# A change to a kernel

A Trainium2 kernel in Tile. Each change is traced through the code before it is run; then its result is given, and at the end why.

## The inputs

From the reference program:

~~~python
D_MODEL = 1024
BATCH = 1
SEQ = 256
DEPTH = 2
N_A_LAYERS = DEPTH // 2
N_B_LAYERS = DEPTH - N_A_LAYERS
D_FF = 4 * D_MODEL
NORM_EPS = 1e-6
CHUNK = 128
SGU_WIDTH = D_MODEL
SGU_GROUPS = 8
SGU_GROUP_DIM = SGU_WIDTH // SGU_GROUPS
N_HEADS = 16
N_KV_HEADS = 4
HEADS_PER_GROUP = N_HEADS // N_KV_HEADS
HEAD_DIM = D_MODEL // N_HEADS
CMP_BLOCK = 32
CMP_STRIDE = 16
CMP_HIDDEN = 4 * HEAD_DIM
SEL_BLOCK = 64
N_SELECT = 16
WINDOW = 512
Q_BLOCK = 16
N_BRANCH = 3
FORCE_SCORE = 1e4
kernel_name = 'yoco_gmlp_nsa_hybrid'
_drawn_inputs = setup_inputs
def setup_inputs(seed: int = 0) -> dict:
    key = jax.random.key(seed)
    ks = jax.random.split(key, 32)
    f32 = jnp.float32
    D = D_MODEL
    n = lambda k, shape, s: jax.random.normal(k, shape, f32) * s
    HD = N_HEADS * HEAD_DIM
    return {
        'x': n(ks[0], (BATCH, SEQ, D), 1.0),
        'c': n(ks[1], (BATCH, D), 1.0),
        'ada_w': n(ks[2], (DEPTH, D, 6 * D), D ** -0.5),
        'ada_b': n(ks[3], (DEPTH, 6 * D), 0.05),
        'norm_g': 1.0 + n(ks[4], (DEPTH, 4, D), 0.1),
        'a_w_in': n(ks[5], (N_A_LAYERS, D, 2 * SGU_WIDTH), D ** -0.5),
        'a_ln_g': 1.0 + n(ks[6], (N_A_LAYERS, SGU_WIDTH), 0.1),
        'a_ln_b': n(ks[7], (N_A_LAYERS, SGU_WIDTH), 0.05),
        'a_w_s': n(ks[8], (N_A_LAYERS, SGU_GROUPS, CHUNK, CHUNK), CHUNK ** -0.5),
        'a_b_s': 1.0 + n(ks[9], (N_A_LAYERS, SGU_GROUPS, CHUNK), 0.1),
        'a_w_out': n(ks[10], (N_A_LAYERS, SGU_WIDTH, D), SGU_WIDTH ** -0.5),
        'kv_ada_w': n(ks[11], (D, 2 * D), D ** -0.5),
        'kv_ada_b': n(ks[12], (2 * D,), 0.05),
        'kv_norm_g': 1.0 + n(ks[13], (D,), 0.1),
        'kv_w': n(ks[14], (D, 2 * N_BRANCH * N_KV_HEADS * HEAD_DIM), D ** -0.5),
        'cmp_pos': n(ks[15], (2, CMP_BLOCK, HEAD_DIM), 0.5),
        'cmp_w1': n(ks[16], (2, CMP_BLOCK * HEAD_DIM, CMP_HIDDEN), (CMP_BLOCK * HEAD_DIM) ** -0.5),
        'cmp_b1': n(ks[17], (2, CMP_HIDDEN), 0.05),
        'cmp_w2': n(ks[18], (2, CMP_HIDDEN, HEAD_DIM), CMP_HIDDEN ** -0.5),
        'cmp_b2': n(ks[19], (2, HEAD_DIM), 0.05),
        'b_w_in': n(ks[20], (N_B_LAYERS, D, HD + N_BRANCH * N_HEADS), D ** -0.5),
        'b_w_out': n(ks[21], (N_B_LAYERS, HD, D), HD ** -0.5),
        'ff_w_in': n(ks[22], (DEPTH, D, D_FF), D ** -0.5),
        'ff_w_out': n(ks[23], (DEPTH, D_FF, D), D_FF ** -0.5),
    }
def setup_inputs(seed=0):
    import zlib
    import numpy as np
    out = dict(_drawn_inputs(seed))
    spreads = {}
    factors = {'a_ln_b': 3.981, 'cmp_b1': 6.759, 'cmp_b2': 3.673}
    for name, (base, spread) in spreads.items():
        noise = np.random.default_rng([zlib.crc32(name.encode()), seed]).standard_normal(out[name].shape)
        drawn = base * np.exp(spread * noise) if base else spread * noise
        out[name] = __import__('jax').numpy.asarray(drawn.astype(out[name].dtype))
    for name, factor in factors.items():
        out[name] = (out[name] * factor).astype(out[name].dtype)
    return out
~~~

## The kernel

This version passes the check below.

~~~python
from contextlib import ExitStack
import concourse.bass as bass
import concourse.tile as tile
from concourse import mybir
from concourse.masks import make_identity
from concourse._compat import with_exitstack
F32 = mybir.dt.float32
F32R = mybir.dt.float32r
AF = mybir.ActivationFunctionType
ALU = mybir.AluOpType
AX = mybir.AxisListType
PSUM = bass.MemoryType.PSUM
P = 128
D = 1024
KB = D // P
T = 256
FF = 4096
EPS = 1e-6
NEG = -1e30
RING = 7
LAG = 5
ADA_PE = {"sh10", "sc10", "g10", "sh20", "g11", "sh21", "sc21"}
RATES = (1.5, 0.75, 0.9, 0.3)
@with_exitstack
def trunk(ctx: ExitStack, tc: tile.TileContext, x, c, ada_w, ada_b, norm_g, a_w_in, a_ln_g, a_ln_b,
          a_w_s, a_b_s, a_w_out, kv_ada_w, kv_ada_b, kv_norm_g, kv_w, cmp_pos, cmp_w1, cmp_b1,
          cmp_w2, cmp_b2, b_w_in, b_w_out, ff_w_in, ff_w_out, out):
    nc = tc.nc
    cp = ctx.enter_context(tc.tile_pool(name="cp", bufs=1))
    rawp = ctx.enter_context(tc.tile_pool(name="rawp", bufs=6))
    wp = ctx.enter_context(tc.tile_pool(name="wp", bufs=RING))
    hp = ctx.enter_context(tc.tile_pool(name="hp", bufs=2))
    accp = ctx.enter_context(tc.tile_pool(name="accp", bufs=1))
    tp = ctx.enter_context(tc.tile_pool(name="tp", bufs=4))
    rp = ctx.enter_context(tc.tile_pool(name="rp", bufs=3))
    gp = ctx.enter_context(tc.tile_pool(name="gp", bufs=2))
    sp = ctx.enter_context(tc.tile_pool(name="sp", bufs=14))
    psY = ctx.enter_context(tc.tile_pool(name="psY", bufs=4, space=PSUM))
    psA = ctx.enter_context(tc.tile_pool(name="psA", bufs=2, space=PSUM))
    psT = ctx.enter_context(tc.tile_pool(name="psT", bufs=2, space=PSUM))
    def tmp(name, dt=F32, shape=(P, D)):
        return tp.tile(list(shape), dt, tag="tmp", name=name)
    def pt_tile(name, dt=F32):
        return psT.tile([P, 512], dt, tag="t", name=name)
    def y_tile(name):
        return psY.tile([P, 512], F32, tag="y", name=name)
    def half(hf):
        return slice(hf * 512, hf * 512 + 512)
    def blocks(ap):
        return ap.rearrange("p (k q) -> p k q", q=P)
    xs = [cp.tile([P, D], F32, tag=f"x{ck}", name=f"x{ck}") for ck in range(2)]
    rows = tmp("rows", shape=(P, 2, P))
    nc.scalar.dma_start(rows[112:120, 0, :], c.rearrange("b (k p) -> (b k) p", p=P))
    nc.scalar.dma_start(rows[0:64, 0, :], norm_g.rearrange("l j (k p) -> (l j k) p", p=P))
    nc.scalar.dma_start(rows[64:72, 0, :], kv_norm_g.rearrange("(k p) -> k p", p=P))
    nc.scalar.dma_start(rows[72:80, 0, :], a_b_s.rearrange("l g t -> (l g) t"))
    nc.scalar.dma_start(rows[80:112, 0, :], cmp_pos.rearrange("j (o q) d -> (j o) (q d)", q=2))
    nc.scalar.dma_start(rows[0:96, 1, :], ada_b.rearrange("l (k p) -> (l k) p", p=P))
    nc.scalar.dma_start(rows[96:112, 1, :], kv_ada_b.rearrange("(k p) -> k p", p=P))
    ident = cp.tile([P, P], F32, tag="ident", name="ident")
    make_identity(nc, ident)
    identr = cp.tile([P, P], F32R, tag="identr", name="identr")
    nc.vector.tensor_copy(identr, ident)
    ones = cp.tile([P, P], F32, tag="ones", name="ones")
    nc.gpsimd.memset(ones, 1.0)
    mhalf = cp.tile([P, 1], F32, tag="mhalf", name="mhalf")
    nc.gpsimd.memset(mhalf, -0.5)
    sel = cp.tile([P, 2, P], F32, tag="sel", name="sel")
    nc.gpsimd.memset(sel, 0.0)
    for q in range(4):
        nc.gpsimd.memset(sel[32 * q:32 * q + 1, q % 2, :], 1.0)
    maskn = cp.tile([P, 2, P], F32R, tag="maskn", name="maskn")
    mk = tmp("mk", shape=(P, 2, P))
    nc.gpsimd.memset(mk, 0.0)
    nc.gpsimd.affine_select(out=mk, in_=mk, compare_op=ALU.is_ge, fill=NEG, base=0,
                            pattern=[[0, 2], [-1, P]], channel_multiplier=1)
    nc.vector.tensor_copy(maskn, mk)
    cval = cp.tile([P, 2, 16], F32, tag="cval", name="cval")
    cneg = cp.tile([P, 2, 16], F32, tag="cneg", name="cneg")
    nc.gpsimd.memset(cval, 1.0)
    nc.gpsimd.memset(cneg, 0.0)
    for t_, fill in ((cval, 0.0), (cneg, NEG)):
        nc.gpsimd.affine_select(out=t_, in_=t_, compare_op=ALU.is_ge, fill=fill, base=-31,
                                pattern=[[P, 2], [-16, 16]], channel_multiplier=1)
    pt = pt_tile("pt_rows")
    nc.tensor.transpose(pt[:, 0:120], rows[:120, 0, :], ident[:120, :120])
    nc.tensor.transpose(pt[:, 128:240], rows[:112, 1, :], ident[:112, :112])
    cols = cp.tile([P, 120], F32, tag="cols", name="cols")
    nc.vector.tensor_copy(cols, pt[:, 0:120])
    bcols = cp.tile([P, 112], F32, tag="bcols", name="bcols")
    nc.vector.tensor_copy(bcols, pt[:, 128:240])
    def ngcol(i):
        return cols[:, i * 8:(i + 1) * 8]
    bscol = cols[:, 72:80]
    poscol = cols[:, 80:112]
    cact = cp.tile([P, KB], F32, tag="cact", name="cact")
    nc.scalar.activation(cact, cols[:, 112:120], AF.Exp, scale=-1.0)
    nc.vector.tensor_scalar(cact, cact, 1.0, None, ALU.add)
    nc.vector.reciprocal(cact, cact)
    nc.vector.tensor_tensor(cact, cact, cols[:, 112:120], ALU.mult)
    cact32 = cp.tile([P, KB, 32], F32, tag="cact32", name="cact32")
    nc.vector.tensor_copy(cact32, cact[:, :, None].to_broadcast([P, KB, 32]))
    modcol = {}
    modrow = {}
    def ada_vec(key, w_ap, b_ap, bcol, kind, ng, on_pe):
        def raw_tile(kb):
            raw = rawp.tile([P, D], F32, tag="raw", name=f"aw_{key}_{kb}")
            nc.sync.dma_start(raw, w_ap[kb * P:(kb + 1) * P, :])
            return raw
        if on_pe:
            pv = y_tile(f"pv_{key}")
            if kind == "row":
                br = tmp(f"br_{key}")
                nc.sync.dma_start(br[0:1, :], b_ap)
                for hf in range(2):
                    nc.tensor.matmul(pv[32 * hf:32 * hf + 32, :], ones[0:1, 0:32], br[0:1, half(hf)],
                                     start=True, stop=False)
            for kb in range(KB):
                raw = raw_tile(kb)
                for hf in range(2):
                    q = 32 * (2 * (kb % 2) + hf)
                    nc.tensor.matmul(pv[q:q + 32, :], cact32[:, kb, :], raw[:, half(hf)],
                                     start=(kb == 1 or (kb == 0 and kind != "row")), stop=(kb >= KB - 2))
                yield
            rb = rp.tile([P, 512], F32, tag="r", name=f"rb_{key}")
            nc.scalar.activation(rb, pv, AF.Copy)
        else:
            acc = accp.tile([P, D], F32, tag="acc", name=f"acc_{key}")
            if kind == "row":
                nc.gpsimd.memset(acc, 0.0)
                nc.sync.dma_start(acc[0:1, :], b_ap)
            for kb in range(KB):
                raw = raw_tile(kb)
                cs = cact[:, kb:kb + 1]
                if kb == 0 and kind != "row":
                    nc.vector.tensor_scalar(acc, raw, cs, None, ALU.mult)
                else:
                    nc.vector.scalar_tensor_tensor(acc, raw, cs, acc, ALU.mult, ALU.add)
                yield
        if kind == "row":
            def finish():
                ngb = tmp(f"ngb_{key}")
                nc.sync.dma_start(ngb, ng.partition_broadcast(P))
                g = gp.tile([P, D], F32, tag="g", name=f"g_{key}")
                for hf in range(2):
                    pg = pt_tile(f"pg_{key}_{hf}")
                    if on_pe:
                        nc.tensor.matmul(pg, sel[:, hf, :], rb, start=True, stop=True)
                    else:
                        nc.tensor.matmul(pg, ones, acc[:, half(hf)], start=True, stop=True)
                    nc.vector.tensor_tensor(g[:, half(hf)], pg, ngb[:, half(hf)], ALU.mult)
                return g
            modrow[key] = finish()
        else:
            col = cp.tile([P, KB], F32, tag=f"col_{key}", name=f"col_{key}")
            if on_pe:
                pc = pt_tile(f"pc_{key}")
                for j in range(4):
                    nc.tensor.transpose(pc[:, j * P:(j + 1) * P], rb[:, j * P:(j + 1) * P], ident)
                nc.vector.tensor_reduce(col.rearrange("p (h j) -> p h j", h=2),
                                        pc.rearrange("p (j a h r) -> p h j a r", j=4, a=2, h=2)[:, :, :, :, 0],
                                        AX.X, ALU.add)
            else:
                for hf in range(2):
                    pc = pt_tile(f"pc_{key}_{hf}")
                    for j in range(4):
                        kb = hf * 4 + j
                        nc.tensor.transpose(pc[:, j * P:(j + 1) * P], acc[:, kb * P:(kb + 1) * P], ident)
                    nc.vector.tensor_reduce(col[:, hf * 4:hf * 4 + 4], blocks(pc), AX.X, ALU.add)
            nc.vector.tensor_tensor(col, col, bcols[:, bcol:bcol + 8], ALU.add)
            if ng is not None:
                nc.vector.scalar_tensor_tensor(col, col, 1.0, ng, ALU.add, ALU.mult)
            modcol[key] = col
        yield
    def ada_layer(l, idx, name, kind, ng, on_pe):
        return ada_vec(f"{name}{l}", ada_w[l, :, idx * D:(idx + 1) * D], ada_b[l:l + 1, idx * D:(idx + 1) * D],
                       l * 48 + idx * 8, kind, ng, on_pe)
    bg = [
        ada_layer(0, 0, "sh1", "col", None, "sh10" in ADA_PE),
        ada_layer(0, 1, "sc1", "col", ngcol(0), "sc10" in ADA_PE),
        ada_layer(0, 2, "g1", "row", norm_g[0, 1, :], "g10" in ADA_PE),
        ada_layer(0, 3, "sh2", "col", None, "sh20" in ADA_PE),
        ada_layer(0, 4, "sc2", "col", ngcol(2), "sc20" in ADA_PE),
        ada_layer(0, 5, "g2", "row", norm_g[0, 3, :], "g20" in ADA_PE),
        ada_vec("kvsh", kv_ada_w[:, 0:D], None, 96, "col", None, "kvsh" in ADA_PE),
        ada_vec("kvsc", kv_ada_w[:, D:2 * D], None, 104, "col", ngcol(8), "kvsc" in ADA_PE),
        ada_layer(1, 0, "sh1", "col", None, "sh11" in ADA_PE),
        ada_layer(1, 1, "sc1", "col", ngcol(4), "sc11" in ADA_PE),
        ada_layer(1, 2, "g1", "row", norm_g[1, 1, :], "g11" in ADA_PE),
        ada_layer(1, 3, "sh2", "col", None, "sh21" in ADA_PE),
        ada_layer(1, 4, "sc2", "col", ngcol(6), "sc21" in ADA_PE),
        ada_layer(1, 5, "g2", "row", norm_g[1, 3, :], "g21" in ADA_PE),
    ]
    starts = [0] * 5 + [1] * 5 + [2] * 3 + [3]
    phase = [0]
    def bg_step():
        while bg and starts[-len(bg)] <= phase[0]:
            try:
                next(bg[0])
                return
            except StopIteration:
                bg.pop(0)
    def need(*keys):
        while any(k not in modcol and k not in modrow for k in keys):
            bg_step()
    def gate_row(key):
        need(key)
        return modrow[key]
    wcache = {}
    def weight(key, dst_src):
        if key in wcache:
            return wcache.pop(key)
        raw = rawp.tile([P, D], F32, tag="raw", name=f"w_{key}")
        n = dst_src(raw)
        hi = wp.tile([P, D], F32R, tag="hi", name=f"wh_{key}")
        lo = wp.tile([P, D], F32R, tag="lo", name=f"wl_{key}")
        nc.scalar.activation(hi[:, :n], raw[:, :n], AF.Copy)
        nc.vector.tensor_tensor(lo[:, :n], raw[:, :n], hi[:, :n].bitcast(F32), ALU.subtract)
        wcache[key] = (hi, lo)
        return hi, lo
    def w512(key, w_ap, s, n0):
        def load(raw):
            nc.sync.dma_start(raw.rearrange("p (k n) -> p k n", k=2),
                              w_ap[s * 2 * P:(s + 1) * 2 * P, n0:n0 + 512].rearrange("(k p) n -> p k n", p=P))
            return D
        return weight(key, load)
    def w1024(key, w_ap, kb):
        def load(raw):
            nc.sync.dma_start(raw, w_ap[kb * P:(kb + 1) * P, :])
            return D
        return weight(key, load)
    def mm3(ps, hh, hl, wh, wl, start, stop):
        nc.tensor.matmul(ps, hh, wh, start=start, stop=False)
        nc.tensor.matmul(ps, hh, wl, start=False, stop=False)
        nc.tensor.matmul(ps, hl, wh, start=False, stop=stop)
    def split_out(hi, lo, src):
        nc.scalar.activation(hi, src, AF.Copy)
        nc.vector.tensor_tensor(lo, src, hi.bitcast(F32), ALU.subtract)
    def small(name, n=1):
        return sp.tile([P, 16], F32, tag="small", name=name)[:, :n]
    def rms_rstd(srcs, name):
        v = small(f"ms_{name}", 2)
        for hf in range(2):
            junk = rp.tile([P, 512], F32, tag="r", name=f"junk_{name}_{hf}")
            nc.scalar.activation(junk, srcs[hf], AF.Square, scale=1.0 / 32.0, accum_out=v[:, hf:hf + 1])
        rs = small(f"rs_{name}")
        nc.gpsimd.tensor_scalar(rs, v[:, 0:1], v[:, 1:2], EPS, ALU.add, ALU.add)
        nc.gpsimd.tensor_tensor(rs, rs, mhalf, ALU.pow)
        return rs
    def hpair(name):
        return (hp.tile([P, KB, P], F32R, tag="hh", name=f"hh_{name}"),
                hp.tile([P, KB, P], F32R, tag="hl", name=f"hl_{name}"))
    def modulated(name, parts, sh, sc):
        need(sh, sc)
        hh, hl = hpair(name)
        h = tmp(f"h_{name}")
        for hf in range(2):
            for j in range(4):
                kb = hf * 4 + j
                nc.vector.tensor_scalar(h[:, kb * P:(kb + 1) * P], parts[hf][:, j * P:(j + 1) * P],
                                        modcol[sc][:, kb:kb + 1], modcol[sh][:, kb:kb + 1], ALU.mult, ALU.add)
            split_out(hh[:, hf * 4:hf * 4 + 4, :], hl[:, hf * 4:hf * 4 + 4, :], blocks(h[:, half(hf)]))
        return hh, hl
    def normed(ck, name):
        x_ = xs[ck]
        rs = rms_rstd([x_[:, half(0)], x_[:, half(1)]], f"x{name}")
        xh = tmp(f"xh_{name}")
        parts = []
        for hf in range(2):
            nc.vector.tensor_scalar(xh[:, half(hf)], x_[:, half(hf)], rs, None, ALU.mult)
            pt = pt_tile(f"ptx_{name}_{hf}")
            for j in range(4):
                kb = hf * 4 + j
                nc.tensor.transpose(pt[:, j * P:(j + 1) * P], xh[:, kb * P:(kb + 1) * P], ident)
            parts.append(pt)
        return parts
    def residual(ck, y, gkey, name):
        g = gate_row(gkey)
        t = tmp(f"res_{name}")
        for hf in range(2):
            nc.vector.tensor_tensor(t[:, half(hf)], y[hf], g[:, half(hf)], ALU.mult)
        rs = rms_rstd(y, f"y{name}")
        for hf in range(2):
            q = half(hf)
            nc.vector.scalar_tensor_tensor(xs[ck][:, q], t[:, q], rs, xs[ck][:, q], ALU.mult, ALU.add)
    def proj512(ck, name, w_ap, n0, pair):
        hh, hl = pair
        pa = psA.tile([P, 512], F32, tag="a", name=f"pa_{name}_{n0}_{ck}")
        for s in range(4):
            wh, wl = w512(f"{name}_{n0}_{s}", w_ap, s, n0)
            for j in range(2):
                kb = 2 * s + j
                q = slice(j * 512, j * 512 + 512)
                mm3(pa, hh[:, kb, :], hl[:, kb, :], wh[:, q], wl[:, q], kb == 0, kb == KB - 1)
            yield pa
    def acc1024(y, hh, hl, wh, wl, start, stop):
        for hf in range(2):
            q = slice(hf * 512, hf * 512 + 512)
            mm3(y[hf], hh, hl, wh[:, q], wl[:, q], start, stop)
    def transpose_split(src, hh, hl, name):
        pt = pt_tile(f"pts_{name}")
        for j in range(4):
            nc.tensor.transpose(pt[:, j * P:(j + 1) * P], src[:, j * P:(j + 1) * P], ident)
        split_out(hh, hl, pt.rearrange("p (k q) -> p k q", q=P))
    def feed_forward(ck, l):
        nm = f"ff{l}_{ck}"
        pair = modulated(nm, normed(ck, nm), f"sh2{l}", f"sc2{l}")
        y = [y_tile(f"y_{nm}_{hf}") for hf in range(2)]
        parts = {}
        def stage_in(fb):
            pa = None
            for pa in proj512(ck, f"fi{l}", ff_w_in[l], fb * 512, pair):
                yield
            r = rp.tile([P, 512], F32, tag="r", name=f"r_{nm}_{fb}")
            nc.scalar.activation(r, pa, AF.Relu)
            nc.scalar.activation(r, r, AF.Square)
            hh = rp.tile([P, 4, P], F32R, tag="rh", name=f"rh_{nm}_{fb}", bufs=4)
            hl = rp.tile([P, 4, P], F32R, tag="rl", name=f"rl_{nm}_{fb}", bufs=4)
            transpose_split(r, hh, hl, f"{nm}_{fb}")
            parts[fb] = (hh, hl)
        yield from stage_in(0)
        for fb in range(8):
            if fb < 7:
                yield from stage_in(fb + 1)
            hh, hl = parts.pop(fb)
            for j in range(4):
                kb = fb * 4 + j
                wh, wl = w1024(f"fo{l}_{kb}", ff_w_out[l], kb)
                acc1024(y, hh[:, j, :], hl[:, j, :], wh, wl, kb == 0, kb == 31)
                yield
        residual(ck, y, f"g2{l}", nm)
    sgu = {}
    def sgu_setup(pool):
        lng = pool.tile([P, D], F32, tag="lng", name="lng", bufs=1)
        lnb = pool.tile([P, D], F32, tag="lnb", name="lnb", bufs=1)
        ws = tmp("ws", shape=(P, 8, P))
        nc.sync.dma_start(ws, a_w_s[0].rearrange("g t s -> t g s"))
        nc.sync.dma_start(lng, a_ln_g[0, :].partition_broadcast(P))
        nc.sync.dma_start(lnb, a_ln_b[0, :].partition_broadcast(P))
        nc.gpsimd.affine_select(out=ws, in_=ws, compare_op=ALU.is_ge, fill=0.0, base=0,
                                pattern=[[0, 8], [-1, P]], channel_multiplier=1)
        wsT = pool.tile([P, 8, P], F32, tag="wsT", name="wsT", bufs=1)
        for hf in range(2):
            pt = pt_tile(f"ptws_{hf}")
            for j in range(4):
                nc.tensor.transpose(pt[:, j * P:(j + 1) * P], ws[:, hf * 4 + j, :], ident)
            nc.vector.tensor_copy(wsT[:, hf * 4:hf * 4 + 4, :], pt.rearrange("p (k q) -> p k q", q=P))
        sgu.update(lng=lng, lnb=lnb, wsT=wsT)
    def gmlp(ck, pool):
        nm = f"mix0_{ck}"
        pair = modulated(nm, normed(ck, nm), "sh10", "sc10")
        v = pool.tile([P, D], F32, tag="v", name=f"v_{ck}")
        u = pool.tile([P, D], F32, tag="u", name=f"u_{ck}")
        mix = None
        for b in (2, 3, 0, 1):
            pa = None
            for pa in proj512(ck, "ain", a_w_in[0], b * 512, pair):
                if ck == 0 and not sgu:
                    nc.sync.dma_start(xs[1], x[0, P:2 * P, :])
                    sgu_setup(sgu_pool)
                yield
            dst = v if b >= 2 else u
            q = slice((b % 2) * 512, (b % 2) * 512 + 512)
            nc.scalar.activation(dst[:, q], pa, AF.Gelu_apprx_tanh)
            if b == 3:
                st = small(f"st_{ck}", 12)
                for hf in range(2):
                    nc.vector.bn_stats(st[:, hf * 6:hf * 6 + 6], v[:, hf * 512:hf * 512 + 512])
                mv = small(f"mv_{ck}", 2)
                nc.vector.bn_aggr(mv, st)
                rs = small(f"rs_ln_{ck}")
                nc.gpsimd.tensor_scalar(rs, mv[:, 1:2], EPS, None, ALU.add)
                nc.gpsimd.tensor_tensor(rs, rs, mhalf, ALU.pow)
                nc.vector.tensor_scalar(v, v, mv[:, 0:1], rs, ALU.subtract, ALU.mult)
                nc.vector.tensor_tensor(v, v, sgu["lng"], ALU.mult)
                nc.vector.tensor_tensor(v, v, sgu["lnb"], ALU.add)
                mix = [y_tile(f"mix_{ck}_{hf}") for hf in range(2)]
                for g in range(8):
                    nc.tensor.matmul(mix[g // 4][:, (g % 4) * P:(g % 4 + 1) * P], sgu["wsT"][:, g, :],
                                     v[:, g * P:(g + 1) * P], start=True, stop=True)
        for g in range(8):
            q = slice(g * P, (g + 1) * P)
            nc.vector.scalar_tensor_tensor(u[:, q], mix[g // 4][:, (g % 4) * P:(g % 4 + 1) * P], bscol[:, g:g + 1], u[:, q], ALU.add, ALU.mult)
        hh, hl = hpair(f"ao_{ck}")
        for hf in range(2):
            transpose_split(u[:, hf * 512:hf * 512 + 512], hh[:, hf * 4:hf * 4 + 4, :],
                            hl[:, hf * 4:hf * 4 + 4, :], f"ao_{ck}_{hf}")
        sgu[f"h{ck}"] = (hh, hl)
    def gmlp_out(ck):
        hh, hl = sgu[f"h{ck}"]
        y = [y_tile(f"y_mix0_{ck}_{hf}") for hf in range(2)]
        for kb in range(KB):
            wh, wl = w1024(f"aout_{kb}", a_w_out[0], kb)
            acc1024(y, hh[:, kb, :], hl[:, kb, :], wh, wl, kb == 0, kb == KB - 1)
            yield
        residual(ck, y, "g10", f"mix0_{ck}")
    at = {}
    def nsa_setup(pool):
        at["kT"] = pool.tile([P, 4, 2, 2, T], F32R, tag="kT", name="kT", bufs=1)
        at["V"] = pool.tile([P, 2, 2, 256], F32, tag="V", name="V", bufs=1)
        at["kT2"] = pool.tile([P, 2, 4, P], F32, tag="kT2", name="kT2", bufs=1)
        at["kcH"] = pool.tile([P, 4, 16], F32R, tag="kcH", name="kcH", bufs=1)
        at["kcL"] = pool.tile([P, 4, 16], F32R, tag="kcL", name="kcL", bufs=1)
        at["gate"] = [pool.tile([P, 16, 3], F32, tag=f"gate{i}", name=f"gate{i}", bufs=1) for i in range(2)]
    def keys_values(ck, pair, pool):
        kT, V, kT2 = at["kT"], at["V"], at["kT2"]
        tok = slice(ck * P, (ck + 1) * P)
        for blk in (0, 1, 2):
            pa = None
            for pa in proj512(ck, "kv", kv_w, blk * 512, pair):
                yield
            if blk:
                br = blk - 1
                ke = tmp(f"ke_{ck}_{br}", F32R, (P, 2, 4, 2, 64))
                kp = pa[:, 0:256].rearrange("p (g d) -> p g d", d=64)
                for dup in range(2):
                    nc.scalar.activation(ke[:, 0, :, dup, :], kp, AF.Copy)
                for dup in range(2):
                    nc.vector.tensor_tensor(ke[:, 1, :, dup, :], kp, ke[:, 0, :, dup, :].bitcast(F32), ALU.subtract)
                nc.scalar.activation(V[:, ck, br, :], pa[:, 256:512], AF.Copy)
                for hl in range(2):
                    pt = pt_tile(f"ptk_{ck}_{br}_{hl}", F32R)
                    for g in range(4):
                        nc.tensor.transpose(pt[:, g * P:(g + 1) * P],
                                            ke[:, hl, g, :, :].rearrange("p a d -> p (a d)"), identr)
                    nc.scalar.activation(kT[:, :, hl, br, tok], blocks(pt), AF.Copy)
            else:
                kd = tmp(f"kd_{ck}", F32, (P, 8, 2, 64))
                kp = pa.rearrange("p (g d) -> p g d", d=64)
                nc.scalar.activation(kd[:, :, 0, :], kp, AF.Copy)
                nc.vector.tensor_copy(kd[:, :, 1, :], kp)
                for j in range(2):
                    pt = pt_tile(f"ptc_{ck}_{j}")
                    for g in range(4):
                        nc.tensor.transpose(pt[:, g * P:(g + 1) * P],
                                            kd[:, j * 4 + g, :, :].rearrange("p a d -> p (a d)"), ident)
                    pv = pt.rearrange("p (g q two) -> p g q two", g=4, two=2)
                    nc.scalar.activation(kT2[0:64, j, :, ck * 64:ck * 64 + 64], pv[0:64, :, :, 0], AF.Copy)
                    nc.vector.tensor_copy(kT2[64:128, j, :, ck * 64:ck * 64 + 64], pv[64:128, :, :, 1])
                if ck == 1:
                    compress(pool)
    def compress(pool):
        kT2 = at["kT2"]
        w2r = pool.tile([P, 2, 2, 64], F32, tag="w2r", name="w2r", bufs=1)
        nc.scalar.dma_start(w2r, cmp_w2.rearrange("j (k p) d -> p j k d", p=P))
        w2k = pool.tile([P, 2, 2, 64], F32, tag="w2k", name="w2k", bufs=1)
        for dup in range(2):
            nc.gpsimd.tensor_copy(w2k[:, :, dup, :], w2r[:, 0, :, :])
        b1 = rp.tile([1, 2, 256], F32, tag="r", name="b1")
        nc.scalar.dma_start(b1, cmp_b1[None, :, :])
        b2c = pool.tile([P, 1], F32, tag="b2c", name="b2c", bufs=1)
        for dup in range(2):
            nc.scalar.dma_start(b2c[dup * 64:dup * 64 + 64, :], cmp_b2[0, :].rearrange("(d o) -> d o", o=1))
        b2r = pool.tile([P, 64], F32, tag="b2r", name="b2r", bufs=1)
        nc.scalar.dma_start(b2r, cmp_b2[1, :].partition_broadcast(P))
        ph = psA.tile([P, 512], F32, tag="a", name="ph")
        for oh in range(2):
            blk = []
            for j in range(2):
                bt = rp.tile([P, 8, 4, 15], F32, tag="rl", name=f"blk_{j}_{oh}", bufs=4)
                for i in range(8):
                    o = oh * 8 + i
                    nc.vector.tensor_scalar(bt[:, i, :, :], kT2[:, j, :, o:o + 113:8],
                                            poscol[:, j * 16 + o:j * 16 + o + 1], None, ALU.add)
                blk.append(bt)
            for q in range(2):
                for j in range(2):
                    raw = rawp.tile([P, 4, 256], F32, tag="raw", name=f"w1_{j}_{oh}_{q}")
                    k0 = (oh * 2 + q) * 512
                    nc.sync.dma_start(raw, cmp_w1[j, k0:k0 + 512, :].rearrange("(o p) n -> p o n", p=P))
                    for i in range(4):
                        nc.tensor.matmul(ph[64 * j:64 * j + 60, 0:256],
                                         blk[j][:, q * 4 + i, :, :].rearrange("p g c -> p (g c)"), raw[:, i, :],
                                         start=(oh == 0 and q == 0 and i == 0), stop=False)
        for j in range(2):
            nc.tensor.matmul(ph[64 * j:64 * j + 60, 0:256], ones[0:1, 0:60], b1[:, j, :], start=False, stop=True)
        hid = rp.tile([P, 256], F32, tag="r", name="hid")
        for j in range(2):
            nc.scalar.activation(hid[64 * j:64 * j + 60, :], ph[64 * j:64 * j + 60, 0:256], AF.Gelu_apprx_tanh)
        hk = pool.tile([P, 2, 4, 16], F32, tag="hk", name="hk", bufs=1)
        hv = [rp.tile([P, 4, 4, 32], F32, tag="rl", name=f"hv_{k}", bufs=4) for k in range(2)]
        nc.gpsimd.memset(hk, 0.0)
        for k in range(2):
            nc.gpsimd.memset(hv[k], 0.0)
        for k in range(2):
            for j in range(2):
                pt = pt_tile(f"pth_{k}_{j}")
                s = slice(64 * j, 64 * j + 60)
                nc.tensor.transpose(pt[:, 0:60], hid[s, k * P:(k + 1) * P], ident[s, s])
                src = pt[:, 0:60].rearrange("p (g c) -> p g c", g=4)
                if j == 0:
                    nc.vector.tensor_copy(hk[:, k, :, 0:15], src)
                else:
                    for h in range(4):
                        nc.vector.tensor_copy(hv[k][:, :, h, 0:15], src)
        pk = pt_tile("pk")
        for k in range(2):
            nc.tensor.matmul(pk[:, 0:64], w2k[:, k, :, :].rearrange("p a d -> p (a d)"),
                             hk[:, k, :, :].rearrange("p g c -> p (g c)"), start=(k == 0), stop=(k == 1))
        kc = pool.tile([P, 4, 16], F32, tag="kc", name="kc", bufs=1)
        nc.vector.tensor_scalar(kc, pk[:, 0:64].rearrange("p (g c) -> p g c", g=4), b2c, None, ALU.add)
        split_out(at["kcH"], at["kcL"], kc)
        pv = pt_tile("pv")
        for g in range(4):
            for k in range(2):
                nc.tensor.matmul(pv[:, g * 64:g * 64 + 64], hv[k][:, g, :, :].rearrange("p h c -> p (h c)"),
                                 w2r[:, 1, k, :], start=(k == 0), stop=(k == 1))
        at["vc"] = pool.tile([P, 4, 4, 64], F32, tag="kT2", name="vc", bufs=1)
        nc.gpsimd.memset(at["vc"], 0.0)
        for h in range(4):
            s = slice(32 * h, 32 * h + 32)
            nc.vector.tensor_tensor(at["vc"][s, :, h, :], pv[s, 0:256].rearrange("p (g d) -> p g d", g=4),
                                    b2r[s, None, :].to_broadcast([32, 4, 64]), ALU.add)
        at["cmp"] = True
    def queries(ck, pair, b, pool):
        pa = None
        for pa in proj512(ck, "bin", b_w_in[0], b * 512, pair):
            yield
        qs = tmp(f"qs_{ck}_{b}", F32R, (P, 8, 2, 64))
        qp = pa.rearrange("p (h d) -> p h d", d=64)
        nc.scalar.activation(qs[:, :, 0, :], qp, AF.Copy, scale=0.125)
        nc.vector.scalar_tensor_tensor(qs[:, :, 1, :], qp, 0.125, qs[:, :, 0, :].bitcast(F32), ALU.mult, ALU.subtract)
        for gg in range(2):
            qT = pool.tile([P, 4, P], F32R, tag="qT", name=f"qT_{ck}_{b}_{gg}", bufs=4)
            pt = pt_tile(f"ptq_{ck}_{b}_{gg}", F32R)
            for h in range(4):
                nc.tensor.transpose(pt[:, h * P:(h + 1) * P],
                                    qs[:, gg * 4 + h, :, :].rearrange("p a d -> p (a d)"), identr)
            nc.scalar.activation(qT, blocks(pt), AF.Copy)
            at[f"q{ck}_{b * 2 + gg}"] = qT
    def gates(ck, pair):
        hh, hl = pair
        def load(raw):
            nc.sync.dma_start(raw[:, 0:384].rearrange("p (k n) -> p k n", k=8),
                              b_w_in[0, :, 1024:1072].rearrange("(k p) n -> p k n", p=P))
            return 384
        wh, wl = weight("gate", load)
        pa = psA.tile([P, 512], F32, tag="a", name=f"pg_{ck}")
        for kb in range(KB):
            q = slice(kb * 48, kb * 48 + 48)
            mm3(pa[:, 0:48], hh[:, kb, :], hl[:, kb, :], wh[:, q], wl[:, q], kb == 0, kb == KB - 1)
        gt = at["gate"][ck].rearrange("p h r -> p (h r)")
        nc.scalar.activation(gt, pa[:, 0:48], AF.Exp, scale=-1.0)
        nc.vector.tensor_scalar(gt, gt, 1.0, None, ALU.add)
        nc.vector.reciprocal(gt, gt)
        yield
    def scores(ck, g, pool):
        kT = at["kT"]
        qT = at[f"q{ck}_{g}"]
        nk = (ck + 1) * P
        per = 2 - ck
        pr = [pool.tile([P, 2, nk], F32, tag=f"p{ck}", name=f"p_{ck}_{g}_{h}", bufs=5 - 2 * ck)
              if ck == 0 or h >= 2 else rp.tile([P, 2, nk], F32, tag="rl", name=f"p_{ck}_{g}_{h}", bufs=4)
              for h in range(4)]
        den = small(f"den_{ck}_{g}", 8)
        for h0 in range(0, 4, per):
            sc = psA.tile([P, per, 2, nk], F32, tag="a", name=f"sc_{ck}_{g}_{h0}")
            mx = small(f"mx_{ck}_{g}_{h0}", 2 * per)
            for i in range(per):
                for hl in range(2):
                    nc.tensor.matmul(sc[:, i, :, :], qT[:, h0 + i, :], kT[:, g, hl, :, 0:nk],
                                     start=(hl == 0), stop=False)
                nc.tensor.matmul(sc[:, i, :, ck * P:ck * P + P], identr, maskn, start=False, stop=True)
            nc.vector.tensor_reduce(mx.rearrange("p (i r) -> p i r", r=2), sc, AX.X, ALU.max, negate=True)
            for i in range(per):
                for br in range(2):
                    n = (h0 + i) * 2 + br
                    nc.scalar.activation(pr[h0 + i][:, br, :], sc[:, i, br, :], AF.Exp,
                                         bias=mx[:, 2 * i + br:2 * i + br + 1], accum_out=den[:, n:n + 1])
            for i in range(per):
                yield
        return pr, den
    def weighted(ck, g, pr, den, oT):
        V = at["V"]
        gate = at["gate"][ck]
        cf = small(f"cf_{ck}_{g}", 8)
        nc.vector.reciprocal(cf, den)
        nc.vector.tensor_tensor(cf.rearrange("p (h r) -> p h r", r=2), cf.rearrange("p (h r) -> p h r", r=2),
                                gate[:, 4 * g:4 * g + 4, 1:3], ALU.mult)
        o = oT[64 * (g % 2):64 * (g % 2) + 64, :]
        for br in range(2):
            for h in range(4):
                nc.vector.tensor_scalar(pr[h][:, br, :], pr[h][:, br, :], cf[:, h * 2 + br:h * 2 + br + 1],
                                        None, ALU.mult)
            for kc in range(ck + 1):
                pt = pt_tile(f"ptp_{ck}_{g}_{br}_{kc}")
                for h in range(4):
                    nc.tensor.transpose(pt[:, h * P:(h + 1) * P], pr[h][:, br, kc * P:(kc + 1) * P], ident)
                pT = rp.tile([P, 512], F32, tag="rh", name=f"pT_{ck}_{g}_{br}_{kc}", bufs=4)
                if kc == 1:
                    nc.vector.tensor_copy(pT, pt)
                else:
                    nc.scalar.activation(pT, pt, AF.Copy)
                nc.tensor.matmul(o, V[:, kc, br, g * 64:g * 64 + 64], pT, start=(br == 0 and kc == 0), stop=False)
    def attend_cmp(ck, p2, oT):
        gate = at["gate"][ck][:, 8 * p2:8 * p2 + 8, 0]
        cs = psA.tile([P, 8, 16], F32, tag="a", name=f"cs_{ck}_{p2}")
        for gg in range(2):
            g = 2 * p2 + gg
            qT = at[f"q{ck}_{g}"]
            for h in range(4):
                nc.tensor.matmul(cs[:, gg * 4 + h, :], qT[:, h, :], at["kcH"][:, g, :], start=True, stop=False)
                nc.tensor.matmul(cs[:, gg * 4 + h, :], qT[:, h, :], at["kcL"][:, g, :], start=False, stop=True)
        nm = f"{ck}_{p2}"
        shp = [P, 8, 16]
        sm = rp.tile(shp, F32, tag="r", name=f"sm_{nm}")
        nc.vector.tensor_tensor(sm, cs, cneg[:, None, ck, :].to_broadcast(shp), ALU.add)
        mx = small(f"cmx_{nm}", 8)
        nc.vector.tensor_reduce(mx, sm, AX.X, ALU.max)
        nc.vector.tensor_tensor(sm, sm, mx[:, :, None].to_broadcast(shp), ALU.subtract)
        nc.scalar.activation(sm, sm, AF.Exp)
        nc.vector.tensor_tensor(sm, sm, cval[:, None, ck, :].to_broadcast(shp), ALU.mult)
        den = small(f"cden_{nm}", 8)
        nc.vector.tensor_reduce(den, sm, AX.X, ALU.add)
        nc.vector.tensor_scalar(den, den, 0.5, None, ALU.max)
        nc.vector.reciprocal(den, den)
        nc.vector.tensor_tensor(den, den, gate, ALU.mult)
        pc = rp.tile([P, 8, 32], F32, tag="r", name=f"pc_{nm}")
        nc.gpsimd.memset(pc, 0.0)
        nc.vector.tensor_tensor(pc[:, :, 0:16], sm, den[:, :, None].to_broadcast(shp), ALU.mult)
        pt = pt_tile(f"ptcm_{nm}")
        for gg in range(2):
            nc.tensor.transpose(pt[:, gg * P:(gg + 1) * P],
                                pc[:, 4 * gg:4 * gg + 4, :].rearrange("p h c -> p (h c)"), ident)
        pcT = rp.tile([P, 2, P], F32, tag="rh", name=f"pcT_{nm}", bufs=4)
        nc.scalar.activation(pcT, pt[:, 0:256].rearrange("p (g q) -> p g q", q=P), AF.Copy)
        for gg in range(2):
            for h in range(4):
                nc.tensor.matmul(oT[64 * gg:64 * gg + 64, h * P:(h + 1) * P], at["vc"][:, 2 * p2 + gg, h, :],
                                 pcT[:, gg, :], start=False, stop=(h == 3))
    def nsa(ck, pool):
        nm = f"mix1_{ck}"
        parts = normed(ck, nm)
        xT = tmp(f"xT_{nm}")
        for hf in range(2):
            nc.scalar.activation(xT[:, half(hf)], parts[hf], AF.Copy)
        kvpair = modulated(f"kv_{ck}", parts, "kvsh", "kvsc")
        yield from keys_values(ck, kvpair, pool)
        bpair = modulated(f"b_{ck}", [xT[:, half(0)], xT[:, half(1)]], "sh11", "sc11")
        yield from gates(ck, bpair)
        hh = hl = None
        for p2 in range(2):
            yield from queries(ck, bpair, p2, pool)
            oT = y_tile(f"oT_{ck}_{p2}")
            for gg in range(2):
                pr, den = yield from scores(ck, 2 * p2 + gg, pool)
                weighted(ck, 2 * p2 + gg, pr, den, oT)
            while "cmp" not in at:
                yield "wait"
            attend_cmp(ck, p2, oT)
            if p2 == 0:
                o0 = oT
            else:
                hh, hl = hpair(f"o_{ck}")
                for i, o in enumerate((o0, oT)):
                    split_out(hh[:, 4 * i:4 * i + 4, :], hl[:, 4 * i:4 * i + 4, :], blocks(o))
            yield
        at[f"o{ck}"] = (hh, hl)
    def nsa_out(ck):
        hh, hl = at[f"o{ck}"]
        y = [y_tile(f"y_mix1_{ck}_{hf}") for hf in range(2)]
        for p2 in range(2):
            for h in range(4):
                kb = p2 * 4 + h
                def load(raw):
                    for gp2 in range(2):
                        r0 = ((2 * p2 + gp2) * 4 + h) * 64
                        nc.sync.dma_start(raw[gp2 * 64:gp2 * 64 + 64, :], b_w_out[0, r0:r0 + 64, :])
                    return D
                wh, wl = weight(f"bout_{kb}", load)
                acc1024(y, hh[:, kb, :], hl[:, kb, :], wh, wl, kb == 0, kb == KB - 1)
                yield
        residual(ck, y, "g11", f"mix1_{ck}")
    def drive(stages):
        gens = [stages(0), stages(1)]
        done = [False, False]
        pos = [0, 0]
        waiting = False
        credit = 0.0
        while not all(done):
            if not done[0] and (done[1] or (pos[0] - pos[1] <= LAG and not waiting)):
                ck = 0
            else:
                ck = 1
            try:
                if next(gens[ck]) == "wait":
                    waiting = "cmp" not in at
                    continue
                waiting = waiting and "cmp" not in at
                pos[ck] += 1
            except StopIteration:
                done[ck] = True
            if ck == 0:
                credit += RATES[phase[0]]
                while credit >= 1.0:
                    credit -= 1.0
                    bg_step()
    state = {}
    def chunk(ck):
        if ck == 0:
            phase[0] = 0
        yield from gmlp(ck, sgu_pool)
        if ck == 1:
            sgu_cm.__exit__(None, None, None)
        yield from gmlp_out(ck)
        if ck == 0:
            phase[0] = 1
        yield from feed_forward(ck, 0)
        if ck == 0:
            phase[0] = 2
            state["cm"] = tc.tile_pool(name="nsa", bufs=1)
            state["np"] = state["cm"].__enter__()
            nsa_setup(state["np"])
        yield from nsa(ck, state["np"])
        if ck == 1:
            state["cm"].__exit__(None, None, None)
        yield from nsa_out(ck)
        if ck == 0:
            phase[0] = 3
        yield from feed_forward(ck, 1)
        for hf in range(2):
            nc.sync.dma_start(out[0, ck * P:(ck + 1) * P, half(hf)], xs[ck][:, half(hf)])
        yield
    nc.sync.dma_start(xs[0], x[0, 0:P, :])
    need("sh10", "sc10")
    sgu_cm = tc.tile_pool(name="sgu", bufs=2)
    sgu_pool = sgu_cm.__enter__()
    drive(chunk)
_INS = ['x', 'c', 'ada_w', 'ada_b', 'norm_g', 'a_w_in', 'a_ln_g', 'a_ln_b', 'a_w_s', 'a_b_s', 'a_w_out',
        'kv_ada_w', 'kv_ada_b', 'kv_norm_g', 'kv_w', 'cmp_pos', 'cmp_w1', 'cmp_b1', 'cmp_w2', 'cmp_b2',
        'b_w_in', 'b_w_out', 'ff_w_in', 'ff_w_out']
_OUTS = [((1, 256, 1024), 'float32')]
def kernel(**inputs):
    import numpy as _np
    import concourse.bacc as _bacc
    import concourse.tile as _tile
    from concourse import mybir as _mybir
    from concourse.bass_utils import run_bass_kernel_spmd as _run
    nc = _bacc.Bacc("TRN2", target_bir_lowering=False, num_devices=1)
    arrays, args = {}, []
    for name in _INS:
        a = _np.ascontiguousarray(inputs[name])
        arrays[f"in_{name}_dram"] = a
        args.append(nc.dram_tensor(f"in_{name}_dram", a.shape, _mybir.dt.from_np(a.dtype), kind="ExternalInput").ap())
    for i, (shape, dtype) in enumerate(_OUTS):
        dt = _mybir.dt.from_np(_np.dtype(dtype))
        args.append(nc.dram_tensor(f"out_{i}_dram", shape, dt, kind="ExternalOutput").ap())
    with _tile.TileContext(nc) as tc:
        trunk(tc, *args)
    r = _run(nc, [arrays], core_ids=[0])
    return r.results[0]["out_0_dram"]
~~~

## The check

Each version is built for the chip and then run in the instruction-level simulator with its race detector on. The run must end, and the outputs must be finite and agree with the reference within bounds. A version can fail by a data race, a semaphore race, a deadlock, NaN or inf, wrong values, a read of memory that it has not written, or a refusal by the build. The simulator fills memory that was never written with NaN and refuses most reads of bytes that still belong to an earlier tile. Tile gives a tile its slot at its first write; tiles of one tag take their slots in the order in which the code first writes them, while other ready work may be reordered; a deadlock over slots is found when the kernel is built. The race detector takes semaphore waits and drains, with what follows from them, as order. Queue order serves between TensorE's matmuls and transposes, except in the row-tile case below; on another engine it does not order a compute instruction's write after an earlier compute instruction's read, whatever the distance. It also counts as data races, when nothing orders them, two engines on one PSUM bank and 32-partition quadrant, reads included; two matmuls from different row tiles of one tiling mode into one bank and quadrant; and two Pool instructions in which different Q7 cores both read or both write the same 16 partitions, the cores being counted from each operand's start partition. A wait on an engine's compute instruction covers its earlier compute instructions. Most reads of SBUF or PSUM bytes last written under another tensor's name are refused, padding included.

## Change 1, to the kernel above

~~~diff
--- before.py
+++ after.py
@@ -20,6 +20,7 @@
 RING = 7
 LAG = 5
 ADA_PE = {"sh10", "sc10", "g10", "sh20", "g11", "sh21", "sc21"}
+RA = (8, 0.5)
 RATES = (1.5, 0.75, 0.9, 0.3)
 @with_exitstack
 def trunk(ctx: ExitStack, tc: tile.TileContext, x, c, ada_w, ada_b, norm_g, a_w_in, a_ln_g, a_ln_b,
@@ -691,7 +692,7 @@
             except StopIteration:
                 done[ck] = True
             if ck == 0:
-                credit += RATES[phase[0]]
+                credit += RATES[phase[0]] if phase[0] or pos[0] > RA[0] else RA[1]
                 while credit >= 1.0:
                     credit -= 1.0
                     bg_step()
~~~

### Trace

1. The diff has two hunks.
 - `RA = (8, 0.5)` is a new module constant. It touches no tile and no name the kernel already uses.
 - `credit += RATES[phase[0]] if phase[0] or pos[0] > RA[0] else RA[1]` changes how many `bg_step()` calls follow each of chunk 0's first eight steps. It moves the emission of `g10`, `sh20` and `sc20` (tags `raw`, `y`, `r`, `t`, `tmp`, `g`, `acc`). No operand, shape or index changes.

2. Precedence: the conditional expression is the whole right side. In phase 0, `pos` 1..8 add 0.5 and `pos` 9 onward add 1.5; later phases use `RATES`. Both values are exact in binary. Cumulative steps after chunk 0's step p are p=2:1, 8:4, 9:5, 11:8, 12:10, 14:13, 17:17, 18:19, 24:28. The old schedule gave 1.5p, which is 36 at p=24.

3. Is the work done when it is used? After `need("sh10", "sc10")`, the generators left with start 0 are `g10`, `sh20` and `sc20`, nine steps each, 27 in all. Phase 0 has 16 yields in `gmlp` plus 8 in `gmlp_out`, so 24 trips and 28 steps. `g10` ends at p=12, `sh20` at p=18 and `sc20` at p=24. `residual` and `modulated` run in call 25, and `need(...)` covers any shortage anyway. At p=24 the credit is 0 both before and after, and `g20` waits for phase 1 in both. The two versions therefore meet again at that point.

4. PSUM tag `y` has four slots. `pv_g10` is first written at step 1 (p=2) and read out by `nc.scalar.activation(rb, pv, AF.Copy)` at step 9 (p=12). `mix_0` (two tiles) comes in chunk 0's call 9, giving three live. `pv_sh20` now lives from step 10 (p=12) to step 18 (p=18); formerly it ended at p=12.

5. Chunk 1 makes its call p-5 after chunk 0's step p, from `pos[0] - pos[1] <= LAG`. Its call 9, with `mix_1`, falls after p=14. In code order the `y` tiles are `pv_g10`, `mix_0_0`, `mix_0_1`, `pv_sh20`, `mix_1_0`, `mix_1_1`. `mix_1_0` takes `pv_g10`'s slot, but `mix_1_1` is a fifth live tile: a new overlap. Can it become a cycle?

6. `mix_1_1` needs `mix_0` released by `nc.vector.scalar_tensor_tensor(u[:, q], mix[...` in chunk 0's call 17. That needs gelu of blocks 0 and 1, hence the weights of calls 15 and 16.
 - `hi`/`lo` have seven slots, so weight 16 waits for weight 9, whose last readers are chunk 1's call 9 matmuls on `pa` of block 0. They come after the mix matmuls in code but read `hh`, `hl`, `wh`, `wl`, not `mix`.
 - That `pa` takes a `psA` slot freed by the gelu into `v` or by chunk 0's block 0 gelu; neither reads `mix_1`.
 - The first reader of `mix_1` is chunk 1's call 17, after p=22.
 So the release does not depend on the waiting tile, and other ready work may pass the stalled mix matmul. No cycle here.

7. Second overlap: call 17 asks for `y_mix0_0_0` and `y_mix0_0_1` while `pv_sh20` and `mix_1` live, again five. One of `mix_0`'s slots goes to `mix_1_1`, the other to `y_mix0_0_0`; `y_mix0_0_1` waits for `rb_sh20`.
 - That needs the raws of steps 16 and 17. `raw` slots ahead of them go to weights whose `hi` waits reach weight 10, read in chunk 1's call 10.
 - `rb` takes tag `r`, where `rb_g10` is already consumed by the `pg` matmuls and no `junk` tile intervenes before call 25.
 None of this reads `y_mix0_0_1`. Only time is lost. `y_mix0_1` comes at chunk 1's call 17, after `mix_1` is consumed.

8. Other tags: `ngb_g10` and `br_g10` take `tmp` briefly; the `xh` and `h` tiles are already consumed. `g_g10` is the first `g` tile. `acc_sc20` has the single `acc` slot from p=18 to p=24, before `g20`. `pc_sh20` takes a `t` slot after the `ao_0` transposes, which `split_out` releases into `hh` slots freed by chunk 0's projections. The `sgu` pool closes at p=22, and no background tile lives in it.

9. Values: `pv_g10` still starts quadrants 0 and 1 by the bias and 2 and 3 at kb=1. The Trainium skill's PSUM page says `first_mm` clears one bank's bits on the written quadrants. Each `y` tile owns its bank, so interleaving with `mix` clears nothing foreign. Sums keep their order, and every read keeps its producer and name.

10. Forecast: it passes. The riskiest access is the first write of `mix_1_1` with four `y` tiles live. The `scalar_tensor_tensor` that consumes `mix_0` closes it, since it needs nothing from `mix_1`. The remaining doubt is a slot deadlock at build.

Verdict before the run: it passes the check (chance of passing: 90 in 100).

### Result

The version passed the check.

## Why change 1 passed

A near version deadlocked:

~~~text
DeadlockException: Deadlock detected!
Tile acc_g20_1061 (needed by I-1062, InstMemset from kernel.py::130) is waiting for a slot of tag 'acc' of pool 'accp' (bufs=1); all of that tag's slots are held by acc_sc20_815.
Tile pc_sc20_0_999 (needed by I-1000, InstMatmult from kernel.py::168) is waiting for a slot of tag 't' of pool 'psT' (bufs=2); all of that tag's slots are held by ptx_ff0_0_0_981, ptx_ff0_0_1_987.
Tile aw_g20_5_1252 (needed by I-1253, InstDMACopy from kernel.py::108) is waiting for a slot of tag 'raw' of pool 'rawp' (bufs=6); all of that tag's slots are held by aw_g20_0_1064, aw_g20_1_1085, aw_g20_2_1106, aw_g20_3_1158, aw_g20_4_1231, w_fi0_512_3_1240.
[cut]
~~~

From that version to this one:

~~~diff
--- before.py
+++ after.py
@@ -21,5 +21,6 @@
 LAG = 5
 ADA_PE = {"sh10", "sc10", "g10", "sh20", "g11", "sh21", "sc21"}
-RATES = (1.0, 0.75, 0.9, 0.3)
+RA = (8, 0.5)
+RATES = (1.5, 0.75, 0.9, 0.3)
 @with_exitstack
 def trunk(ctx: ExitStack, tc: tile.TileContext, x, c, ada_w, ada_b, norm_g, a_w_in, a_ln_g, a_ln_b,
@@ -692,5 +693,5 @@
                 done[ck] = True
             if ck == 0:
-                credit += RATES[phase[0]]
+                credit += RATES[phase[0]] if phase[0] or pos[0] > RA[0] else RA[1]
                 while credit >= 1.0:
                     credit -= 1.0
~~~

The place most easily broken is the start of chunk 0's first `feed_forward`. In `pair = modulated(nm, normed(ck, nm), ...)` Python runs `normed` first. It fills both `t` slots with `ptx_ff0_0_0` and `ptx_ff0_0_1`, which are read only after `need(sh, sc)` inside `modulated`. If `sc20` is unfinished then, `need` emits `pc_sc20_0`, which wants a `t` slot. Those slots are freed by reads that need `modcol["sc20"]`, made from that same tile: a cycle.

What prevents this is the 1.5 of `RATES = (1.5, 0.75, 0.9, 0.3)`, spent by `credit += RATES[phase[0]] if phase[0] or pos[0] > RA[0] else RA[1]`. Phase 0 has 24 trips, so it gives 8 × 0.5 + 16 × 1.5 = 28 steps. `g10`, `sh20` and `sc20` need 3 × 9 = 27, and the 27th falls at trip 24, before call 25 runs `normed`.

The near version's 1.0 gives 24 steps, leaving `sc20` three short. The message shows exactly that pair: `pc_sc20_0_999` waits for `ptx_ff0_0_0_981` and `ptx_ff0_0_1_987`. `acc_g20_1061` then waits behind `acc_sc20_815`; the `raw` wait is likely a consequence too. The rule, two slots with both holders waiting on the requester, comes from the code and the message.

On a chip. No chip run of this version is shown, and a pass in the simulator leaves that open.

The trace in hindsight. The forecast was right. Step 3's count decided it: 28 steps credited, 27 needed, done at p=24. The same step is false in "`need(...)` covers any shortage anyway": the near version was short by three steps, and calling `need` after `normed` deadlocked on tag `t`. So the trace counted the protection but did not see what it protects against. Step 10 is false in "The riskiest access is the first write of `mix_1_1`"; it is `pc_sc20_0` against the two `ptx_ff0_0` tiles. The pass settles the doubt of steps 5 to 7 and 10 over five live `y` tiles: no slot deadlock at build.

To carry over. When a change slows emission of background work, count whether it is finished before code that fills a PSUM tag and then calls for that work, since late generation may need a slot of the same tag.
